# Tidying of declarations in the two-block kernel's build function: weight views, semaphores and tensor-engine helpers

A Trainium2 kernel in raw Bass, reviewed for correctness before it was run.

## The reference

~~~python
import jax, jax.numpy as jnp
from jax import lax
import numpy as np
D_MODEL = 1024
BATCH = 1
SEQ = 256
DEPTH = 1
N_META = 16
EPS = 1e-6
SB_HEADS = 8
SB_HEAD_DIM = D_MODEL // 16
SB_WIDTH = SB_HEADS * SB_HEAD_DIM
SB_BLOCK = 128
GLA_HEADS = 4
GLA_DV = D_MODEL // 8
GLA_DK = GLA_DV // 2
GLA_WIDTH = GLA_HEADS * GLA_DV
GLA_KW = GLA_HEADS * GLA_DK
GLA_GATE_RANK = 16
GLA_TAU = 16.0
GLA_CHUNK = 64
MIX_WIDTH = SB_WIDTH + GLA_WIDTH
IN_SPLITS = [SB_WIDTH, SB_WIDTH, SB_WIDTH, GLA_KW, GLA_KW, GLA_WIDTH, GLA_WIDTH, GLA_GATE_RANK]
IN_COLS = sum(IN_SPLITS)
PEER_HEADS = 8
PEER_NKEYS = 128
PEER_TOPK = 16
PEER_QDIM = 128
PEER_HALF = PEER_QDIM // 2
N_EXPERTS = PEER_NKEYS * PEER_NKEYS
PEER_BLOCK = 256
def rmsnorm(x, g):
    xf = x.astype(jnp.float32)
    y = xf * lax.rsqrt(jnp.mean(xf * xf, axis=-1, keepdims=True) + EPS)
    return (y * g.astype(jnp.float32)).astype(x.dtype)
def split_heads(t, n):
    b, l, _ = t.shape
    return t.reshape(b, l, n, -1).transpose(0, 2, 1, 3)
def merge_heads(t):
    b, h, l, d = t.shape
    return t.transpose(0, 2, 1, 3).reshape(b, l, h * d)
def sb_query_block(q_blk, q_pos, k, v):
    L = k.shape[2]
    z = jnp.einsum('bhqd,bhkd->bhqk', q_blk, k).astype(jnp.float32) * (SB_HEAD_DIM ** -0.5)
    mask = jnp.arange(L)[None, :] < q_pos[:, None]
    log_1m = jnp.where(mask, jax.nn.log_sigmoid(-z), 0.0)
    between = lax.cumsum(log_1m, axis=3, reverse=True) - log_1m
    a = jnp.where(mask, jnp.exp(jax.nn.log_sigmoid(z) + between), 0.0)
    return jnp.einsum('bhqk,bhkd->bhqd', a, v.astype(jnp.float32)).astype(v.dtype)
def stick_breaking_attention(q, k, v):
    b, h, L, d = q.shape
    n_real = L - N_META
    o_meta = sb_query_block(q[:, :, :N_META], jnp.arange(N_META), k, v)
    starts = N_META + jnp.arange(n_real // SB_BLOCK) * SB_BLOCK
    def body(start):
        qb = lax.dynamic_slice_in_dim(q, start, SB_BLOCK, axis=2)
        return sb_query_block(qb, start + jnp.arange(SB_BLOCK), k, v)
    o_real = lax.map(body, starts)
    o_real = jnp.moveaxis(o_real, 0, 2).reshape(b, h, n_real, d)
    return jnp.concatenate([o_meta, o_real], axis=2)
def gla_chunk(state, xs):
    q, k, v, lg = xs
    C = q.shape[2]
    bcum = jnp.cumsum(lg, axis=2)
    o_inter = jnp.einsum('bhtd,bhde->bhte', q * jnp.exp(bcum), state)
    causal = (jnp.arange(C)[:, None] >= jnp.arange(C)[None, :])[:, :, None]
    diff = bcum[:, :, :, None, :] - bcum[:, :, None, :, :]
    decay = jnp.where(causal, jnp.exp(jnp.where(causal, diff, 0.0)), 0.0)
    attn = jnp.einsum('bhtd,bhsd,bhtsd->bhts', q, k, decay)
    o = o_inter + jnp.einsum('bhts,bhse->bhte', attn, v)
    b_last = bcum[:, :, -1:, :]
    new_state = jnp.exp(b_last[:, :, 0, :])[..., None] * state + \
        jnp.einsum('bhsd,bhse->bhde', k * jnp.exp(b_last - bcum), v)
    return new_state, o
def gated_linear_attention(q, k, v, lg):
    out_dtype = v.dtype
    q, k, v, lg = (t.astype(jnp.float32) for t in (q, k, v, lg))
    b, h, L, dk = q.shape
    dv = v.shape[-1]
    n_real = L - N_META
    n_chunks = n_real // GLA_CHUNK
    state0 = jnp.zeros((b, h, dk, dv), jnp.float32)
    state, o_meta = gla_chunk(state0, (q[:, :, :N_META], k[:, :, :N_META], v[:, :, :N_META], lg[:, :, :N_META]))
    def to_chunks(t):
        return jnp.moveaxis(t[:, :, N_META:].reshape(b, h, n_chunks, GLA_CHUNK, t.shape[-1]), 2, 0)
    _, o_real = lax.scan(gla_chunk, state, (to_chunks(q), to_chunks(k), to_chunks(v), to_chunks(lg)))
    o_real = jnp.moveaxis(o_real, 0, 2).reshape(b, h, n_real, dv)
    return jnp.concatenate([o_meta, o_real], axis=2).astype(out_dtype)
def hybrid_mixer(hn, w_in, w_gate_up, b_gate_up, sb_norm_g, gla_norm_g, w_out):
    proj = hn @ w_in
    offsets = list(np.cumsum(IN_SPLITS)[:-1])
    sbq, sbk, sbv, gq, gk, gv, gr, glr = jnp.split(proj, offsets, axis=-1)
    sb_o = stick_breaking_attention(split_heads(sbq, SB_HEADS), split_heads(sbk, SB_HEADS),
                                    split_heads(sbv, SB_HEADS))
    sb_o = merge_heads(rmsnorm(sb_o, sb_norm_g.reshape(SB_HEADS, 1, SB_HEAD_DIM)))
    lg = jax.nn.log_sigmoid((glr @ w_gate_up + b_gate_up).astype(jnp.float32)) / GLA_TAU
    gla_o = gated_linear_attention(split_heads(gq, GLA_HEADS) * (GLA_DK ** -0.5),
                                   split_heads(gk, GLA_HEADS), split_heads(gv, GLA_HEADS),
                                   split_heads(lg, GLA_HEADS))
    gla_o = merge_heads(rmsnorm(gla_o, gla_norm_g.reshape(GLA_HEADS, 1, GLA_DV))) * jax.nn.silu(gr)
    return jnp.concatenate([sb_o, gla_o], axis=-1) @ w_out
def peer_ffn(hn, w_peer_q, sub_keys1, sub_keys2, expert_u, expert_v):
    b, L, d = hn.shape
    t = hn.reshape(b * L, d)
    T = t.shape[0]
    q = (t @ w_peer_q).reshape(T, PEER_HEADS, 2, PEER_HALF)
    s1 = jnp.einsum('thd,hkd->thk', q[:, :, 0], sub_keys1).astype(jnp.float32)
    s2 = jnp.einsum('thd,hkd->thk', q[:, :, 1], sub_keys2).astype(jnp.float32)
    v1, i1 = lax.top_k(s1, PEER_TOPK)
    v2, i2 = lax.top_k(s2, PEER_TOPK)
    cand = (v1[..., :, None] + v2[..., None, :]).reshape(T, PEER_HEADS, PEER_TOPK * PEER_TOPK)
    cidx = (i1[..., :, None] * PEER_NKEYS + i2[..., None, :]).reshape(T, PEER_HEADS, PEER_TOPK * PEER_TOPK)
    sc, pos = lax.top_k(cand, PEER_TOPK)
    eidx = jnp.take_along_axis(cidx, pos, axis=-1).reshape(T, PEER_HEADS * PEER_TOPK)
    gates = jax.nn.softmax(sc, axis=-1).reshape(T, PEER_HEADS * PEER_TOPK).astype(hn.dtype)
    n_blocks = -(-T // PEER_BLOCK)
    pad = n_blocks * PEER_BLOCK - T
    tb = jnp.pad(t, ((0, pad), (0, 0))).reshape(n_blocks, PEER_BLOCK, d)
    eb = jnp.pad(eidx, ((0, pad), (0, 0))).reshape(n_blocks, PEER_BLOCK, -1)
    gb = jnp.pad(gates, ((0, pad), (0, 0))).reshape(n_blocks, PEER_BLOCK, -1)
    def block(args):
        xt, e, g = args
        act = jax.nn.gelu(jnp.einsum('nkd,nd->nk', expert_u[e], xt), approximate=False)
        return jnp.einsum('nk,nkd->nd', g * act, expert_v[e])
    y = lax.map(block, (tb, eb, gb)).reshape(n_blocks * PEER_BLOCK, d)[:T]
    return y.reshape(b, L, d)
def first_inputs(seed: int = 0) -> dict:
    key = jax.random.key(seed)
    ks = jax.random.split(key, 20)
    n = jax.random.normal
    f = jnp.float32
    return {
        "x": n(ks[0], (BATCH, SEQ, D_MODEL), f),
        "meta_tokens": n(ks[1], (N_META, D_MODEL), f),
        "norm1_g": 1.0 + 0.02 * n(ks[2], (DEPTH, D_MODEL), f),
        "w_in": n(ks[3], (DEPTH, D_MODEL, IN_COLS), f) * D_MODEL ** -0.5,
        "w_gate_up": n(ks[4], (DEPTH, GLA_GATE_RANK, GLA_KW), f) * GLA_GATE_RANK ** -0.5,
        "b_gate_up": 0.1 * n(ks[5], (DEPTH, GLA_KW), f),
        "sb_norm_g": 1.0 + 0.02 * n(ks[6], (DEPTH, SB_WIDTH), f),
        "gla_norm_g": 1.0 + 0.02 * n(ks[7], (DEPTH, GLA_WIDTH), f),
        "w_out": n(ks[8], (DEPTH, MIX_WIDTH, D_MODEL), f) * MIX_WIDTH ** -0.5,
        "norm2_g": 1.0 + 0.02 * n(ks[9], (DEPTH, D_MODEL), f),
        "w_peer_q": n(ks[10], (DEPTH, D_MODEL, PEER_HEADS * PEER_QDIM), f) * D_MODEL ** -0.5,
        "sub_keys1": n(ks[11], (DEPTH, PEER_HEADS, PEER_NKEYS, PEER_HALF), f) * PEER_HALF ** -0.5,
        "sub_keys2": n(ks[12], (DEPTH, PEER_HEADS, PEER_NKEYS, PEER_HALF), f) * PEER_HALF ** -0.5,
        "expert_u": n(ks[13], (DEPTH, N_EXPERTS, D_MODEL), f) * D_MODEL ** -0.5,
        "expert_v": n(ks[14], (DEPTH, N_EXPERTS, D_MODEL), f) * PEER_HEADS ** -0.5,
        "norm_f_g": 1.0 + 0.02 * n(ks[15], (D_MODEL,), f),
    }
def first_block(x, meta_tokens, norm1_g, w_in, w_gate_up, b_gate_up, sb_norm_g, gla_norm_g, w_out,
              norm2_g, w_peer_q, sub_keys1, sub_keys2, expert_u, expert_v, norm_f_g):
    b = x.shape[0]
    meta = jnp.broadcast_to(meta_tokens.astype(x.dtype)[None], (b, N_META, x.shape[-1]))
    h = jnp.concatenate([meta, x], axis=1)
    for l in range(DEPTH):
        h = h + hybrid_mixer(rmsnorm(h, norm1_g[l]), w_in[l], w_gate_up[l], b_gate_up[l],
                             sb_norm_g[l], gla_norm_g[l], w_out[l])
        h = h + peer_ffn(rmsnorm(h, norm2_g[l]), w_peer_q[l], sub_keys1[l], sub_keys2[l],
                         expert_u[l], expert_v[l])
    return rmsnorm(h, norm_f_g)[:, N_META:]
N_HEADS = 8
HEAD_DIM = 128
ATTN_WIDTH = N_HEADS * HEAD_DIM
N_IDX_HEADS = 8
IDX_DIM = 64
TOPK_MAX = 256
CONV_WIDTH = D_MODEL
CONV_K = 3
D_FF = ((8 * D_MODEL // 3 + 255) // 256) * 256
Q_BLOCK = 128
IDX_SCALE = (N_IDX_HEADS ** -0.5) * (IDX_DIM ** -0.5)
_PROJ_SIZES = [ATTN_WIDTH, ATTN_WIDTH, ATTN_WIDTH,
               N_IDX_HEADS * IDX_DIM, IDX_DIM, N_IDX_HEADS,
               CONV_WIDTH, CONV_WIDTH, CONV_WIDTH,
               D_MODEL, D_MODEL]
PROJ_WIDTH = int(sum(_PROJ_SIZES))
PROJ_SPLITS = [int(s) for s in np.cumsum(_PROJ_SIZES)[:-1]]
def rmsnorm_2(x, g):
    xf = x.astype(jnp.float32)
    y = xf * lax.rsqrt(jnp.mean(xf * xf, axis=-1, keepdims=True) + EPS)
    return (y * g.astype(jnp.float32)).astype(x.dtype)
def dsa_attention(q, k, v, q_idx, k_idx, w_idx):
    b, l = q.shape[0], q.shape[1]
    topk = min(TOPK_MAX, l // 4)
    n_blk = -(-l // Q_BLOCK)
    lp = n_blk * Q_BLOCK
    def pad(a):
        return jnp.pad(a, [(0, 0), (0, lp - l)] + [(0, 0)] * (a.ndim - 2))
    q, k, v, q_idx, k_idx, w_idx = (pad(a) for a in (q, k, v, q_idx, k_idx, w_idx))
    key_pos = jnp.arange(lp)
    def to_blocks(a):
        return jnp.moveaxis(a.reshape((b, n_blk, Q_BLOCK) + a.shape[2:]), 1, 0)
    def one_block(args):
        q_b, qi_b, w_b, start = args
        q_pos = start + jnp.arange(Q_BLOCK)
        visible = key_pos[None, :] <= q_pos[:, None]
        rel = jax.nn.relu(jnp.einsum('bthd,bsd->bths', qi_b, k_idx).astype(jnp.float32))
        score = jnp.einsum('bths,bth->bts', rel, w_b.astype(jnp.float32) * IDX_SCALE)
        score = jnp.where(visible[None], score, -jnp.inf)
        _, sel = lax.top_k(score, topk)
        k_sel = jax.vmap(lambda kb, ib: kb[ib])(k, sel)
        v_sel = jax.vmap(lambda vb, ib: vb[ib])(v, sel)
        valid = sel <= q_pos[None, :, None]
        logits = jnp.einsum('bthd,btkhd->bthk', q_b, k_sel).astype(jnp.float32) * (HEAD_DIM ** -0.5)
        logits = jnp.where(valid[:, :, None, :], logits, -jnp.inf)
        p = jax.nn.softmax(logits, axis=-1).astype(v_sel.dtype)
        return jnp.einsum('bthk,btkhd->bthd', p, v_sel)
    starts = jnp.arange(n_blk) * Q_BLOCK
    out = lax.map(one_block, (to_blocks(q), to_blocks(q_idx), to_blocks(w_idx), starts))
    out = jnp.moveaxis(out, 0, 1).reshape(b, lp, N_HEADS, HEAD_DIM)
    return out[:, :l]
def short_conv(u, w):
    return lax.conv_general_dilated(
        u, w[:, None, :].astype(u.dtype), window_strides=(1,), padding=[(CONV_K - 1, 0)],
        dimension_numbers=('NWC', 'WIO', 'NWC'), feature_group_count=u.shape[-1])
def second_inputs(seed: int = 0) -> dict:
    key = jax.random.key(seed)
    ks = jax.random.split(key, 16)
    f32 = jnp.float32
    nrm = lambda k, shape, scale: (jax.random.normal(k, shape, f32) * scale)
    gain = lambda k: 1.0 + 0.02 * jax.random.normal(k, (DEPTH, D_MODEL), f32)
    return {
        "x": nrm(ks[0], (BATCH, SEQ, D_MODEL), 1.0),
        "meta_tokens": nrm(ks[1], (N_META, D_MODEL), 1.0),
        "norm_mix_g": gain(ks[2]),
        "w_in": nrm(ks[3], (DEPTH, D_MODEL, PROJ_WIDTH), D_MODEL ** -0.5),
        "w_attn_out": nrm(ks[4], (DEPTH, ATTN_WIDTH, D_MODEL), ATTN_WIDTH ** -0.5),
        "conv_w": nrm(ks[5], (DEPTH, CONV_K, CONV_WIDTH), CONV_K ** -0.5),
        "w_conv_out": nrm(ks[6], (DEPTH, CONV_WIDTH, D_MODEL), CONV_WIDTH ** -0.5),
        "w_out": nrm(ks[7], (DEPTH, D_MODEL, D_MODEL), D_MODEL ** -0.5),
        "norm_ffn_g": gain(ks[8]),
        "w_gate": nrm(ks[9], (DEPTH, D_MODEL, D_FF), D_MODEL ** -0.5),
        "w_up": nrm(ks[10], (DEPTH, D_MODEL, D_FF), D_MODEL ** -0.5),
        "w_down": nrm(ks[11], (DEPTH, D_FF, D_MODEL), D_FF ** -0.5),
        "norm_final_g": 1.0 + 0.02 * jax.random.normal(ks[12], (D_MODEL,), f32),
    }
def second_block(x, meta_tokens, norm_mix_g, w_in, w_attn_out, conv_w, w_conv_out, w_out,
              norm_ffn_g, w_gate, w_up, w_down, norm_final_g):
    b = x.shape[0]
    meta = jnp.broadcast_to(meta_tokens[None].astype(x.dtype), (b, N_META, x.shape[-1]))
    h = jnp.concatenate([meta, x], axis=1)
    l = h.shape[1]
    for i in range(DEPTH):
        a = rmsnorm_2(h, norm_mix_g[i])
        proj = a @ w_in[i]
        q, k, v, qi, ki, wi, cu, cb, cc, ga, gb = jnp.split(proj, PROJ_SPLITS, axis=-1)
        y_attn = dsa_attention(q.reshape(b, l, N_HEADS, HEAD_DIM),
                               k.reshape(b, l, N_HEADS, HEAD_DIM),
                               v.reshape(b, l, N_HEADS, HEAD_DIM),
                               qi.reshape(b, l, N_IDX_HEADS, IDX_DIM), ki, wi)
        y_attn = y_attn.reshape(b, l, ATTN_WIDTH) @ w_attn_out[i]
        y_conv = (cb * short_conv(cc * cu, conv_w[i])) @ w_conv_out[i]
        mixed = jax.nn.sigmoid(ga) * y_attn + jax.nn.sigmoid(gb) * y_conv
        h = h + mixed @ w_out[i]
        f = rmsnorm_2(h, norm_ffn_g[i])
        h = h + (jax.nn.silu(f @ w_gate[i]) * (f @ w_up[i])) @ w_down[i]
    out = rmsnorm_2(h, norm_final_g)
    return out[:, N_META:]
def setup_inputs(seed=0):
    out = dict(first_inputs(seed))
    for name, value in second_inputs(seed + 1).items():
        if name != "x":
            out[name + "_2"] = value
    return out
def reference(
    x, meta_tokens, norm1_g, w_in, w_gate_up, b_gate_up, sb_norm_g, gla_norm_g, w_out, norm2_g,
    w_peer_q, sub_keys1, sub_keys2, expert_u, expert_v, norm_f_g, meta_tokens_2, norm_mix_g_2,
    w_in_2, w_attn_out_2, conv_w_2, w_conv_out_2, w_out_2, norm_ffn_g_2, w_gate_2, w_up_2,
    w_down_2, norm_final_g_2,
):
    x = first_block(
        x, meta_tokens, norm1_g, w_in, w_gate_up, b_gate_up, sb_norm_g, gla_norm_g, w_out,
        norm2_g, w_peer_q, sub_keys1, sub_keys2, expert_u, expert_v, norm_f_g,
    )
    return second_block(
        x, meta_tokens_2, norm_mix_g_2, w_in_2, w_attn_out_2, conv_w_2, w_conv_out_2, w_out_2,
        norm_ffn_g_2, w_gate_2, w_up_2, w_down_2, norm_final_g_2,
    )
_drawn_inputs = setup_inputs
def setup_inputs(seed=0):
    import zlib
    import numpy as np
    out = dict(_drawn_inputs(seed))
    spreads = {}
    factors = {'norm_ffn_g_2': 4.068, 'norm_final_g_2': 2.824}
    for name, (base, spread) in spreads.items():
        noise = np.random.default_rng([zlib.crc32(name.encode()), seed]).standard_normal(out[name].shape)
        drawn = base * np.exp(spread * noise) if base else spread * noise
        out[name] = __import__('jax').numpy.asarray(drawn.astype(out[name].dtype))
    for name, factor in factors.items():
        out[name] = (out[name] * factor).astype(out[name].dtype)
    return out
~~~

## The kernel before

This version passed the check below.

Parts that the change does not touch are left out, as marked.

~~~python
import math
from contextlib import ExitStack
import numpy as np
import concourse.bass as bass
from concourse import mybir
F32 = mybir.dt.float32
F32R = mybir.dt.float32r
BF16 = mybir.dt.bfloat16
U32 = mybir.dt.uint32
ALU = mybir.AluOpType
ACT = mybir.ActivationFunctionType
AX = mybir.AxisListType
P = 128
D = 1024
C = D // P
META = 16
REAL = 256
T = META + REAL
EPS = 1e-6
SB_HEADS, SB_DIM = 8, 64
GLA_HEADS, GLA_DK, GLA_DV = 4, 64, 128
GLA_RANK, GLA_TAU = 16, 16.0
SUB = 16
SUBS = REAL // SUB
KEY_BUFS = 4
CLAMP = 40.0
PH, NKEYS, TOPK = 8, 128, 16
SLOTS = PH * TOPK
GROUP = 8
HALF_KEYS = NKEYS // 2
HEADS, HEAD_DIM = 8, 128
IDX_HEADS, IDX_DIM = 8, 64
KEEP = min(256, T // 4)
IDX_SCALE = (IDX_HEADS ** -0.5) * (IDX_DIM ** -0.5)
CONV_K = 3
D_FF = ((8 * D // 3 + 255) // 256) * 256
FF = D_FF // P
NEG = -(2.0 ** 100)
TAKEN = -(2.0 ** 127)
COLS = 128
BLOCK = 1024
RING = 4
LEAD = 2
def stages():
    counts = [("w_in_features", 16), ("w_in_values", 8), ("w_out", 8), ("w_peer_q", 8),
              ("expert_u", NKEYS), ("expert_v", NKEYS), ("w_in_2_features", 44),
              ("w_in_2_values", 8), ("w_in_2_gates", 16), ("w_conv_out_2", 8), ("w_attn_out_2", 8), ("w_out_2", 8),
              ("w_gate_up_2", 2 * D_FF // COLS), ("w_down_2", D_FF // COLS)]
    first, at = {}, 0
    for name, n in counts:
        first[name] = at
        at += n
    return first, dict(counts), at
FIRST, COUNT, BLOCKS = stages()
SMALL = {}
_at = 0
for _name, _n in (("glr", C * GLA_RANK), ("meta_2", C * META), ("gate_up", GLA_HEADS * GLA_DK), ("norm1", C), ("norm2", C),
                  ("norm_f", C), ("norm_mix", C), ("norm_ffn", C), ("norm_final", C), ("sb_norm", 4),
                  ("gla_norm", 4), ("b_gate", 2), ("conv", CONV_K * C)):
    SMALL[_name] = (_at, _n)
    _at += _n
SMALL_COLS = _at
KEYS_COLS = PH * NKEYS
KIWI_COLS = C * (2 * IDX_DIM + IDX_HEADS)
TILE0 = {}
_at = 0
for _name, _n in (("w_in_features", 16), ("w_in_values", 12), ("w_out", 8), ("w_peer_q", 8),
                  ("expert_u", NKEYS), ("w_in_2_features", 44), ("w_in_2_values", 12),
                  ("w_in_2_gates", 16), ("w_conv_out_2", 8), ("w_attn_out_2", 8), ("w_out_2", 8), ("w_gate_up_2", 2 * FF)):
    TILE0[_name] = _at
    _at += _n
BANKS = 4
def build(nc, stream, small_dram, keys_dram, kiwi_dram, x_dram, out_dram):
    with ExitStack() as ctx:
        def sb(name, shape, dt=F32):
            return ctx.enter_context(nc.sbuf_tensor(name, shape, dt))
        def sem(name):
            return ctx.enter_context(nc.semaphore(name))
        ps = ctx.enter_context(nc.psum_tensor("ps", [P, 8, 512], F32))
        work = sb("work", [P, NKEYS * REAL])
        ring = sb("ring", [P, RING, BLOCK])
        res = sb("res", [P, C, T])
        w_hi = sb("w_hi", [P, RING, BLOCK], F32R)
        w_lo = sb("w_lo", [P, RING, BLOCK], F32R)
        x_hi = sb("x_hi", [P, C * T], F32R)
        x_lo = sb("x_lo", [P, C * T], F32R)
        small = sb("small", [P, SMALL_COLS])
        ones = sb("ones", [P, P])
        eps = sb("eps", [P, 1])
        zeros = sb("zeros", [P, P])
        ident = sb("ident", [P, P])
        iota = sb("iota", [P, NKEYS])
        onehot1 = sb("onehot1", [P, 2, 3, HALF_KEYS, GROUP], BF16)
        onehot2 = sb("onehot2", [P, 2, NKEYS, GROUP], BF16)
        iota_rows = sb("iota_rows", [P, NKEYS, GROUP], BF16)
        slots = sb("slots", [P, 5, REAL], BF16)
        spare = sb("spare", [P, 2 * T])
        var, rstd = spare[:, 0:T], spare[:, T:2 * T]
        gate_rest, gate_f = spare[:, 0:REAL], spare[:, REAL:2 * REAL]
        def tokens_of(x, n):
            return x[:, 0:C * n].rearrange("p (c t) -> p c t", c=C)
        x_parts = {n: (tokens_of(x_hi, n), tokens_of(x_lo, n)) for n in (T, REAL)}
        def view(name):
            at, n = SMALL[name]
            return small[:, at:at + n]
        glr_w = view("glr").rearrange("p (c n) -> p c n", c=C)
        meta_2 = view("meta_2").rearrange("p (c t) -> p c t", c=C)
        gate_up_w = view("gate_up")
        conv_w = view("conv").rearrange("p (k c) -> p k c", k=CONV_K)
        one_at = {}
        def carve(sizes, offsets=None):
            at, parts = 0, {}
            for name, n in sizes:
                parts[name] = work[:, at:at + n]
                if offsets is not None:
                    offsets[name] = at
                at += n
            assert at <= NKEYS * REAL, at
            return parts
        W = 3 * P
        one = carve([("feat", 16 * T), ("ones_t", T), ("vtok", 3 * D), ("kbd", 4 * P), ("vbd", 512),
                     ("tri", P), ("bdtri", P), ("rep", P), ("win", 2 * P), ("blk64", P), ("hide", W), ("keep", W),
                     ("bdm", 512), ("zm", 9 * W), ("soft", 2 * W), ("sp", 2 * W), ("glrT", T),
                     ("gx", 2 * T), ("gl", 2 * T), ("nb", 2 * T), ("dq", 2 * REAL),
                     ("ke", KEY_BUFS * T), ("kt", KEY_BUFS * T), ("A", 4 * W), ("A0", 4 * REAL),
                     ("sqh", D), ("rh", 2 * D), ("mix", C * REAL), ("sil", 4 * REAL), ("keys", KEYS_COLS), ("sq", C * T)],
                    one_at)
        feat = one["feat"].rearrange("p (n t) -> p n t", n=16)
        vtok = one["vtok"].rearrange("p (k n) -> p k n", k=3)
        kbd = one["kbd"].rearrange("p (n t) -> p n t", n=4)
        zm = one["zm"].rearrange("p (h n) -> p h n", h=9)
        soft = one["soft"].rearrange("p (h n) -> p h n", h=2)
        sp_ = one["sp"].rearrange("p (h n) -> p h n", h=2)
        gx = one["gx"].rearrange("p (j t) -> p j t", j=2)
        gl = one["gl"].rearrange("p (j t) -> p j t", j=2)
        bcum = gl
        nb = one["nb"].rearrange("p (j t) -> p j t", j=2)
        dq = one["dq"].rearrange("p (j t) -> p j t", j=2)
        qbd_flat = work[:, one_at["soft"]:one_at["soft"] + 4 * REAL]
        qbd = qbd_flat.rearrange("p (j i e s) -> p j i e s", j=2, i=SUBS, e=2)
        ke = one["ke"].rearrange("p (n t) -> p n t", n=KEY_BUFS)
        kt = one["kt"].rearrange("p (n t) -> p n t", n=KEY_BUFS)
        rh = one["rh"].rearrange("p (k n) -> p k n", k=2)
        A = one["A"].rearrange("p (h n) -> p h n", h=4)
        A0 = one["A0"].rearrange("p (h n) -> p h n", h=4)
        mix = one["mix"].rearrange("p (c t) -> p c t", c=C)
        sil = one["sil"].rearrange("p (c t) -> p c t", c=4)
        keys_w = one["keys"].rearrange("p (h k) -> p h k", h=PH)
        sq1 = one["sq"]
        act_store = work[:, :].rearrange("p (i t) -> p i t", i=NKEYS)
        base = HALF_KEYS * REAL
        route = {}
        for name, n in (("qp", PH * REAL), ("sc", 16 * 256), ("tv", 256), ("pos", 256), ("ix", 512),
                        ("af", 256), ("bf", 256), ("eq", 2048), ("i1", 256), ("i2", 256), ("gate", 256),
                        ("row1", 256), ("sum", 16), ("rsum", 16), ("v", 32), ("cand", 256), ("ixf", 512),
                        ("pi", 256)):
            route[name] = work[:, base:base + n]
            base += n
        assert base <= NKEYS * REAL
        qp = route["qp"].rearrange("p (h t) -> p h t", h=PH)
        sc = route["sc"].rearrange("p (c n) -> p c n", c=16)
        two = carve([("feat2", 60 * T), ("v2", 3 * D), ("kidup", T), ("wi", 16), ("score", 2 * T),
                     ("rel", 2 * T), ("selb", 2 * T), ("top8", 16), ("vis", 144), ("lm", 2 * T), ("pr", 2 * T),
                     ("stat", 4 * 16), ("pT", 2 * W), ("ya", C * REAL), ("yc", C * REAL),
                     ("yco", C * REAL)])
        kiwi_w = two["ya"][:, 0:KIWI_COLS].rearrange("p (c n) -> p c n", c=C)
        feat2 = two["feat2"].rearrange("p (n t) -> p n t", n=60)
        v2 = two["v2"].rearrange("p (k n) -> p k n", k=3)
        score = two["score"].rearrange("p (t n) -> p t n", t=2)
        rel = two["rel"].rearrange("p (t n) -> p t n", t=2)
        selb = two["selb"].rearrange("p (t n) -> p t n", t=2)
        lm = two["lm"].rearrange("p (t n) -> p t n", t=2)
        pr = two["pr"].rearrange("p (t n) -> p t n", t=2)
        pT = two["pT"].rearrange("p (t n) -> p t n", t=2)
        ya = two["ya"].rearrange("p (c t) -> p c t", c=C)
        yc = two["yc"].rearrange("p (c t) -> p c t", c=C)
        yco = two["yco"].rearrange("p (c t) -> p c t", c=C)
        QI, CU, CC, CB, KF, QF, GA, GB = 0, *range(4, 60, 8)
        ffa = carve([("ffa", FF * REAL), ("sg", 2 * REAL), ("outT", C * REAL)])
        hidden = ffa["ffa"].rearrange("p (n t) -> p n t", n=FF)
        sg = ffa["sg"].rearrange("p (n t) -> p n t", n=2)
        outT = ffa["outT"].rearrange("p (c t) -> p c t", c=C)
        sq_late = work[:, NKEYS * REAL - C * T:]
        landed = [sem(f"landed{i}") for i in range(RING)]
        block_begun, w_hi_ready, w_lo_ready = sem("block_begun"), sem("w_hi_ready"), sem("w_lo_ready")
        x_hi_ready, x_lo_ready = sem("x_hi_ready"), sem("x_lo_ready")
        keys_landed, kiwi_landed = sem("keys_landed"), sem("kiwi_landed")
        x_landed = [sem(f"x_landed{i}") for i in range(4)]
        small_landed, stored = sem("small_landed"), sem("stored")
        zeroed, consts = sem("zeroed"), sem("consts")
        vec_step, act_step, pool_step = sem("vec_step"), sem("act_step"), sem("pool_step")
        tile_ready = sem("tile_ready")
        tile_taken = [sem(f"tile_taken{i}") for i in range(BANKS)]
        squares_ready, folded, sum_ready, root_ready, normed = (
            sem(n) for n in ("squares_ready", "folded", "sum_ready", "root_ready", "normed"))
        glr_ready, glr_taken, gate_logits_ready, gate_biased, gate_soft, decay_ready = (
            sem(n) for n in ("glr_ready", "glr_taken", "gate_logits_ready", "gate_biased",
                             "gate_soft", "decay_ready"))
        kbd_ready, z0_ready, z_ready, z_taken, soft_ready, sp_ready, s_ready, d_ready, a_ready = (
            sem(n) for n in ("kbd_ready", "z0_ready", "z_ready", "z_taken", "soft_ready", "sp_ready",
                             "s_ready", "d_ready", "a_ready"))
        vbd_ready, sb_out_ready, sb_mixed, pe_used_sp = (
            sem(n) for n in ("vbd_ready", "sb_out_ready", "sb_mixed", "pe_used_sp"))
        z0_taken, qbd_zeroed = sem("z0_taken"), sem("qbd_zeroed")
        head_sq, head_sum, head_logged, head_rooted = (
            sem(n) for n in ("head_sq", "head_sum", "head_logged", "head_rooted"))
        q_exp_in, q_exp, q_decayed, k_exp, k_decayed, k_used = (
            sem(n) for n in ("q_exp_in", "q_exp", "q_decayed", "k_exp", "k_decayed", "k_used"))
        gla_masked, gla_meta_taken, gla_out_ready, silu_ready, gla_mixed = (
            sem(n) for n in ("gla_masked", "gla_meta_taken", "gla_out_ready", "silu_ready", "gla_mixed"))
        residual, meta_values_ready = sem("residual"), sem("meta_values_ready")
        key_scores_ready, key_scores_taken, tops_shifted, tops_exp, routed, slots_ready, slots_taken = (
            sem(n) for n in ("key_scores_ready", "key_scores_taken", "tops_shifted", "tops_exp", "routed",
                             "slots_ready", "slots_taken"))
        keys_matched, onehots_ready, gates_ready, gates_applied, y_ready = (
            sem(n) for n in ("keys_matched", "onehots_ready", "gates_ready", "gates_applied", "y_ready"))
        kiwi_ready, kiwi_taken, idx_ready, idx_taken, selected = (
            sem(n) for n in ("kiwi_ready", "kiwi_taken", "idx_ready", "idx_taken", "selected"))
        logits_ready, masked_ready, probs_ready, probs_scaled, probs_turned, turned_taken = (
            sem(n) for n in ("logits_ready", "masked_ready", "probs_ready", "probs_scaled",
                             "probs_turned", "turned_taken"))
        attn_ready, attn_taken, conv_ready, sigmoid_ready, conv_gated, mixed_ready = (
            sem(n) for n in ("attn_ready", "attn_taken", "conv_ready", "sigmoid_ready", "conv_gated",
                             "mixed_ready"))
        vis_ready = sem("vis_ready")
        ACTS0 = 2 * 3
        X_MIX = (ACTS0 + NKEYS) // 2
        X_CONV, X_ATTN, X_MIXED, X_FFN = X_MIX + 1, X_MIX + 2, X_MIX + 3, X_MIX + 4
        HIDDEN0 = 2 * (X_FFN + 1)
        def split_hi(act, b, turn=None):
            if b >= BLOCKS:
                return
            t, k = (0, b % RING) if turn is None else (turn, b % RING)
            act.wait_ge(landed[k], t * 16 + 16 * (b // RING + 1))
            if turn is not None or b >= RING:
                act.wait_ge(block_begun, t * RING + (b - RING + 2))
            nc.scalar.activation(w_hi[:, k, :], ring[:, k, :], ACT.Copy).then_inc(w_hi_ready, 1)
        def split_lo(dve, b, turn=None):
            if b >= BLOCKS:
                return
            t, k = (0, b % RING) if turn is None else (turn, b % RING)
            dve.wait_ge(w_hi_ready, t * RING + (b + 1))
            nc.vector.tensor_tensor(w_lo[:, k, :], ring[:, k, :], w_hi[:, k, :].bitcast(F32),
                                    ALU.subtract).then_inc(w_lo_ready, 1)
        def operand_hi(act, n, src, ready, value, each=1, halves=(0, 1)):
            tokens = src.shape[2]
            for half in halves:
                if ready is not None:
                    act.wait_ge(ready, value + each * half)
                c = slice(4 * half, 4 * half + 4)
                nc.scalar.activation(x_parts[tokens][0][:, c, :], src[:, c, :], ACT.Copy).then_inc(x_hi_ready, 1)
        def operand_lo(dve, n, src, halves=(0, 1)):
            tokens = src.shape[2]
            for half in halves:
                dve.wait_ge(x_hi_ready, 2 * n + half + 1)
                c = slice(4 * half, 4 * half + 4)
                nc.vector.tensor_tensor(x_parts[tokens][1][:, c, :], src[:, c, :],
                                        x_parts[tokens][0][:, c, :].bitcast(F32),
                                        ALU.subtract).then_inc(x_lo_ready, 1)
        def bank_is_free(eng, g, turn=None):
            if turn is not None:
                eng.wait_ge(tile_taken[g % BANKS], turn + g // BANKS)
            elif g >= BANKS:
                eng.wait_ge(tile_taken[g % BANKS], g // BANKS)
        def tile_is_taken(eng, g):
            eng.wait_ge(tile_taken[g % BANKS], g // BANKS + 1)
        def tiles_are_taken(eng, g):
            for bank in range(BANKS):
                eng.wait_ge(tile_taken[bank], (g - bank + BANKS - 1) // BANKS)
        def norm_bank(k):
            return 2 if k in (2, 5) else 7
        def bank_of(g):
            return ps[:, g % BANKS, :]
        block = ctx.enter_context(nc.Block())
        @block.sync
        def _(sp):
            for piece in range(4):
                sp.dma_start(res[:, 2 * piece:2 * piece + 2, :].rearrange("p c t -> p (c t)"),
                             x_dram[:, 2 * T * piece:2 * T * (piece + 1)]).then_inc(x_landed[piece], 16)
            sp.dma_start(small[:, :], small_dram).then_inc(small_landed, 16)
            for b in range(RING):
                sp.dma_start(ring[:, b, :], stream[b]).then_inc(landed[b], 16)
            sp.dma_start(one["keys"], keys_dram).then_inc(keys_landed, 16)
            with sp.Fori(1, BLOCKS // RING) as i:
                for k in range(RING):
                    sp.wait_ge(w_lo_ready, i * RING + (k + 1 - RING))
                    sp.dma_start(ring[:, k, :], stream[i * RING + k]).then_inc(landed[k], 16)
            for b in range(BLOCKS // RING * RING, BLOCKS):
                sp.wait_ge(w_lo_ready, b + 1 - RING)
                sp.dma_start(ring[:, b % RING, :], stream[b]).then_inc(landed[b % RING], 16)
            for half in range(2):
                sp.wait_ge(normed, 2 * 5 + half + 1)
                part = slice(half * 4 * REAL, (half + 1) * 4 * REAL)
                sp.dma_start(out_dram[:, part], outT.rearrange("p c t -> p (c t)")[:, part]).then_inc(stored, 16)
            sp.wait_ge(stored, 32)
        @block.gpsimd
        def _(pool):
            g = nc.gpsimd
            for tile, value in ((ones[:, :], 1.0), (eps[:, :], EPS), (one["ones_t"], 1.0), (zeros[:, :], 0.0), (ident[:, :], 0.0),
                                (one["tri"], 1.0), (one["rep"], 0.0), (one["bdtri"], 1.0), (one["win"], 0.0),
                                (one["blk64"], 1.0), (one["hide"], 0.0), (one["keep"], 1.0),
                                (one["bdm"], 1.0), (one["kbd"], 0.0)):
                g.memset(tile, value).then_inc(zeroed, 1)
            pool.wait_ge(zeroed, 14)
            g.iota(iota[:, :], [[1, NKEYS]], base=0, channel_multiplier=0,
                   allow_small_or_imprecise_dtypes=True).then_inc(consts, 1)
            g.affine_select(out=ident[:, :], in_=ident[:, :], compare_op=ALU.not_equal, fill=1.0, base=0,
                            pattern=[[-1, P]], channel_multiplier=1).then_inc(consts, 1)
            g.affine_select(out=one["tri"], in_=one["tri"], compare_op=ALU.is_ge, fill=0.0, base=0,
                            pattern=[[-1, P]], channel_multiplier=1).then_inc(consts, 1)
            v = one["rep"][0:META, :].rearrange("p (h m) -> p h m", m=META)
            g.affine_select(out=v, in_=v, compare_op=ALU.not_equal, fill=1.0, base=0,
                            pattern=[[0, P // META], [-1, META]], channel_multiplier=1).then_inc(consts, 1)
            g.memset(one["win"][:, P - META:P], 1.0).then_inc(consts, 1)
            for name, fill, off in (("keep", 0.0, 0), ("hide", NEG, -1)):
                for at, n in ((0, 2 * P), (2 * P, P)):
                    v = one[name][:, at:at + n]
                    g.affine_select(out=v, in_=v, compare_op=ALU.is_ge, fill=fill, base=off,
                                    pattern=[[1, n]], channel_multiplier=-1).then_inc(consts, 1)
            for n, (name, groups, size, inner) in enumerate((("bdtri", 8, META, META), ("blk64", 2, 64, 64),
                                                             ("bdm", 8, META, 64))):
                v = one[name].rearrange("p (g n) -> p g n", g=groups)
                g.affine_select(out=v, in_=v, compare_op=ALU.is_ge, fill=0.0, base=size - 1,
                                pattern=[[size, groups], [0, inner]],
                                channel_multiplier=-1).then_inc(pool_step, 1)
                pool.wait_ge(pool_step, n + 1)
                g.affine_select(out=v, in_=v, compare_op=ALU.is_ge, fill=0.0, base=0,
                                pattern=[[-size, groups], [-1 if name == "bdtri" else 0, inner]],
                                channel_multiplier=1).then_inc(consts, 1)
            pool.wait_ge(d_ready, 9)
            g.memset(qbd_flat, 0.0).then_inc(qbd_zeroed, 1)
            pool.wait_ge(y_ready, 1)
            g.memset(two["vis"], 0.0).then_inc(pool_step, 1)
            pool.wait_ge(pool_step, 4)
            g.affine_select(out=two["vis"], in_=two["vis"], compare_op=ALU.is_ge, fill=NEG, base=META,
                            pattern=[[-1, META + P]], channel_multiplier=1).then_inc(vis_ready, 1)
            pool.wait_ge(sigmoid_ready, 1)
            for n in range(C):
                tile_is_taken(pool, TILE0["w_conv_out_2"] + n)
                g.tensor_tensor(yco[:, n, :], yco[:, n, :], feat2[:, GB + n, META:],
                                ALU.mult).then_inc(conv_gated, 1)
        CONSTS = 12
        GLR_AFTER = 4
        @block.tensor
        def _(pe):
            mm = nc.tensor.matmul
            def norm(k, tokens):
                pe.wait_ge(folded, k + 1)
                mm(ps[:, norm_bank(k), 0:tokens], ones[:, 0:P], var[:, 0:tokens], start=True,
                   stop=True).then_inc(sum_ready, 1)
            def parts_ready(b, turn=0):
                pe.wait_ge(w_lo_ready, turn * RING + (b + 1))
            def operand_ready(n):
                pe.wait_ge(x_lo_ready, 2 * n + 2)
            def column_block(b, g, tokens, turn=0, tile_turn=None, owed=False, operand=None):
                parts_ready(b, turn)
                bank_is_free(pe, g, tile_turn)
                k, (xh, xl), out = b % RING, x_parts[tokens], bank_of(g)[:, 0:tokens]
                products = [(c, part) for c in range(C) for part in ("hh", "hl")] + [(c, "lh") for c in range(C)]
                if operand is not None:
                    products = [(c, part) for part in ("hh", "lh", "hl") for c in range(C)]
                for n, (c, part) in enumerate(products):
                    w = w_lo if part == "lh" else w_hi
                    x = xl if part == "hl" else xh
                    if operand is not None and c % 4 == 0 and part != "lh":
                        pe.wait_ge(x_hi_ready if part == "hh" else x_lo_ready, 2 * operand + c // 4 + 1)
                    last = mm(out, w[:, k, c * P:(c + 1) * P], x[:, c, :], start=n == 0, stop=n == 3 * C - 1)
                    if n == 0 or n == 1 and owed:
                        last.then_inc(block_begun, 1)
                last.then_inc(tile_ready, 1)
            def columns(name, tokens, operand, owed=False):
                b0, g0, n = FIRST[name], TILE0[name], COUNT[name]
                looped = n // RING if n > 4 * RING else 0
                if looped:
                    for k in range(RING):
                        column_block(b0 + k, g0 + k, tokens, operand=operand if k == 0 else None)
                    with pe.Fori(1, looped) as i:
                        for k in range(RING):
                            column_block(b0 + k, g0 + k, tokens, i, i)
                for k in range(looped * RING, n):
                    column_block(b0 + k, g0 + k, tokens, owed=owed and k == 0, operand=operand if k == 0 else None)
            def value_blocks(name, between=None):
                xh, xl = x_parts[T]
                for n in range(COUNT[name] // 2):
                    b, g = FIRST[name] + 2 * n, TILE0[name] + 3 * n
                    k = b % RING
                    parts_ready(b + 1)
                    for j in range(3):
                        bank_is_free(pe, g + j)
                        out = bank_of(g + j)[:, 0:2 * COLS].rearrange("p (k n) -> p k n", k=2)
                        at = META + (j - 1) * P if j else 0
                        for c in range(C):
                            hi = w_hi[:, k:k + 2, c * P:(c + 1) * P]
                            lo = w_lo[:, k:k + 2, c * P:(c + 1) * P]
                            i = mm(out, xh[:, c, at:at + P], hi, start=c == 0, stop=False)
                            if c == j == 0:
                                i.then_inc(block_begun, 1)
                            i = mm(out, xh[:, c, at:at + P], lo, start=False, stop=False)
                            if c == j == 0 and n:
                                i.then_inc(block_begun, 1)
                            last = mm(out, xl[:, c, at:at + P], hi, start=False, stop=c == C - 1)
                        last.then_inc(tile_ready, 1)
                        if between is not None:
                            between(3 * n + j)
            pe.wait_ge(zeroed, 14)
            norm(0, T)
            pe.wait_ge(normed, 2)
            pe.wait_ge(small_landed, 16)
            xn = tokens_of(sq1, T)
            for n in range(16):
                column_block(n, n, T, operand=0 if n == 0 else None)
                if n == GLR_AFTER:
                    for c in range(C):
                        last = mm(ps[0:GLA_RANK, 6, 0:T], glr_w[:, c, :], xn[:, c, :], start=c == 0,
                                  stop=c == C - 1)
                    last.then_inc(glr_ready, 1)
            pe.wait_ge(consts, CONSTS)
            pe.wait_ge(glr_taken, 1)
            for j in range(2):
                last = mm(ps[:, 4 + j, 0:T], gate_up_w[0:GLA_RANK, j * P:(j + 1) * P],
                          one["glrT"][0:GLA_RANK, :], start=True, stop=True)
            last.then_inc(gate_logits_ready, 1)
            def meta_scores():
                pe.wait_ge(kbd_ready, 1)
                for p in range(4):
# ... lines 426 to 454 left out
            def stick_breaking(step):
                if step == 0:
                    pe.wait_ge(gate_biased, 2)
                    tiles_are_taken(pe, TILE0["w_in_values"])
                    head_scores(0)
# ... lines 460 to 560 left out
            def row_block(b, turn=0, n=0):
                parts_ready(b, turn)
                pe.wait_ge(x_lo_ready, turn * RING + (n + 1))
                k = b % RING
                xh, xl = xh4[:, k * REAL:(k + 1) * REAL], xl4[:, k * REAL:(k + 1) * REAL]
# ... lines 566 to 594 left out
            for t in range(2):
                for c in range(C):
                    last = mm(ps[:, 5, 8 * t:8 * t + 8], xn[:, c, META + P * t:META + P * t + P],
                              kiwi_w[:, c, P:P + IDX_HEADS], start=c == 0, stop=c == C - 1)
            last.then_inc(kiwi_ready, 1)
            for n in range(16):
                t, h = n // 8, n % 8
                if n % 2 == 0:
                    column_block(b0 + 4 + n // 2, g0 + 4 + n // 2, T)
                if n == 0:
                    tiles_are_taken(pe, g0 + 4)
                    pe.wait_ge(kiwi_taken, 2)
                elif n > 1:
                    pe.wait_ge(idx_taken, n - 1)
                seen = META + P * (t + 1)
                rows = slice(64 * (h % 2), 64 * (h % 2) + 64)
                mm(ps[:, 4 + n % 2, 0:seen], feat2[rows, QI + h // 2, META + P * t:META + P * t + P],
                   two["kidup"][rows, 0:seen], start=True, stop=True).then_inc(idx_ready, 1)
            with pe.Fori(3, 11) as i:
                for k in range(RING):
# ... lines 615 to 647 left out
            b0, g0 = FIRST["w_in_2_gates"], TILE0["w_in_2_gates"]
            pe.wait_ge(idx_taken, 16)
            attention_scores(0)
            for n in range(18):
# ... lines 652 to 680 left out
        def _(act):
# ... lines 682 to 714 left out
            for n in range(16):
# ... lines 716 to 718 left out
                if n == GLR_AFTER:
                    act.wait_ge(glr_ready, 1)
                    a(one["glrT"][0:GLA_RANK, :], ps[0:GLA_RANK, 6, 0:T], ACT.Copy).then_inc(glr_taken, 1)
            tiles_are_taken(act, TILE0["w_in_values"])
            a(sil, feat[:, 12:16, META:], ACT.Silu).then_inc(silu_ready, 1)
            nc.scalar.preload_act_table_set("natural_log_exp_and_others")
            act.wait_ge(gate_biased, 2)
            link(a(gl, gx, ACT.Abs))
            link(a(gl, gl, ACT.Exp, scale=-1.0))
            a(gl, gl, ACT.Ln, bias=1.0).then_inc(gate_soft, 1)
            def softness(n, cols):
                if n < 8:
# ... lines 731 to 851 left out
            ahead(b0 + 4)
            act.wait_ge(kiwi_ready, 1)
            a(two["kidup"], ps[:, 4, 0:T], ACT.Copy).then_inc(kiwi_taken, 1)
            a(two["wi"], ps[:, 5, 0:16], ACT.Copy, scale=IDX_SCALE).then_inc(kiwi_taken, 1)
            for n in range(4, 12):
                if n > 4:
# ... lines 858 to 947 left out
        def _(dve):
# ... lines 949 to 998 left out
            for n in range(16):
                ahead(n)
                if n % 2:
                    take(n, feat[:, n, :], T)
            dve.wait_ge(gate_logits_ready, 1)
            bg = SMALL["b_gate"][0]
            for j in range(2):
                ts(gx[:, j, :], ps[:, 4 + j, 0:T], small[:, bg + j:bg + j + 1], None, ALU.add).then_inc(gate_biased, 1)
            tiles_are_taken(dve, 16)
            for h in range(8):
# ... lines 1009 to 1048 left out
            tt(one["vbd"], ps[:, 6, :], one["bdm"], ALU.mult).then_inc(vbd_ready, 1)
            dve.wait_ge(gate_soft, 1)
            link(stt(gx, gx, 0.0, gl, ALU.min, ALU.subtract))
            for j in range(2):
# ... lines 1053 to 1121 left out
            R = route
# ... lines 1123 to 1231 left out
            def row_operand(src, n, b, turn=None):
                k, t = b % RING, 0 if turn is None else turn
                dve.wait_ge(x_hi_ready, t * RING + (n + 1))
                part = slice(k * REAL, (k + 1) * REAL)
                tt(x_lo[:, part], src, x_hi[:, part].bitcast(F32), ALU.subtract).then_inc(x_lo_ready, 1)
                ahead(b, turn)
            dve.wait_ge(slots_taken, 2)
# ... lines 1239 to 1278 left out
            for n in range(5):
                ahead(b0 + n)
            dve.wait_ge(kiwi_taken, 2)
            dve.wait_ge(vis_ready, 1)
            for t in range(2):
                seen = META + P * (t + 1)
                for h in range(IDX_HEADS):
                    n = 8 * t + h
                    if n % 2 == 0 and n:
                        ahead(b0 + 4 + n // 2)
                    dve.wait_ge(idx_ready, n + 1)
                    out = score[:, t, 0:seen] if h == 0 else rel[:, n % 2, 0:seen]
                    ts(out, ps[:, 4 + n % 2, 0:seen], 0.0, two["wi"][:, n:n + 1], ALU.max,
                       ALU.mult).then_inc(idx_taken, 1)
                    dve.wait_ge(idx_taken, n + 1)
                    if h:
                        link(tt(score[:, t, 0:seen], score[:, t, 0:seen], out, ALU.add))
# ... lines 1296 to 1299 left out
            for t in range(2):
# ... lines 1301 to 1311 left out
                link(tt(part, part, two["vis"], ALU.add))
            at = SMALL["conv"][0]
            u = feat2[:, CU:CU + 8, :]
            for c in range(C):
                ahead(b)
                b += 1
                if c == 0:
                    tiles_are_taken(dve, g0 + CB + 8)
                w = [small[:, at + C * k + c:at + C * k + c + 1] for k in range(CONV_K)]
                link(tt(u[:, c, :], u[:, c, :], feat2[:, CC + c, :], ALU.mult))
                link(ts(yc[:, c, :], u[:, c, META:], w[2], None, ALU.mult))
                for k in (1, 0):
                    off = META - (CONV_K - 1) + k
                    link(stt(yc[:, c, :], u[:, c, off:off + REAL], w[k], yc[:, c, :], ALU.mult, ALU.add))
                i = tt(yc[:, c, :], yc[:, c, :], feat2[:, CB + c, META:], ALU.mult)
# ... lines 1327 to 1397 left out
def kernel(**inputs):
# ... lines 1399 to 1430 left out
    parts = {
# ... lines 1432 to 1437 left out
        "b_gate": a["b_gate_up"][0].reshape(2, P).T,
        "conv": a["conv_w_2"][0].reshape(CONV_K * C, P).T,
    }
    small = np.concatenate([parts[k].reshape(P, n) for k, (_, n) in SMALL.items()], axis=1)
# ... lines 1442 to 1448 left out
    dram = {k: nc.dram_tensor(f"in_{k}", v.shape, F32, kind="ExternalInput").ap() for k, v in arrays.items()}
    out = nc.dram_tensor("out_dram", (P, C * REAL), F32, kind="ExternalOutput").ap()
# ... lines 1451 to 1455 left out
~~~

## The change

The change trims the declarations of `build` to the names that the engine programs use. It drops a rearranged view of the convolution weights, two semaphores from two groups that are unpacked together, and a small wait helper in the tensor-engine program. The instruction streams, buffers, waits and increments of every engine are meant to stay as they were.

~~~diff
--- before.py
+++ after.py
@@ -105,9 +105,8 @@
             return small[:, at:at + n]
         glr_w = view("glr").rearrange("p (c n) -> p c n", c=C)
         meta_2 = view("meta_2").rearrange("p (c t) -> p c t", c=C)
         gate_up_w = view("gate_up")
-        conv_w = view("conv").rearrange("p (k c) -> p k c", k=CONV_K)
         one_at = {}
         def carve(sizes, offsets=None):
             at, parts = 0, {}
             for name, n in sizes:
@@ -192,11 +191,11 @@
         tile_ready = sem("tile_ready")
         tile_taken = [sem(f"tile_taken{i}") for i in range(BANKS)]
         squares_ready, folded, sum_ready, root_ready, normed = (
             sem(n) for n in ("squares_ready", "folded", "sum_ready", "root_ready", "normed"))
-        glr_ready, glr_taken, gate_logits_ready, gate_biased, gate_soft, decay_ready = (
+        glr_ready, glr_taken, gate_logits_ready, gate_biased, gate_soft = (
             sem(n) for n in ("glr_ready", "glr_taken", "gate_logits_ready", "gate_biased",
-                             "gate_soft", "decay_ready"))
+                             "gate_soft"))
         kbd_ready, z0_ready, z_ready, z_taken, soft_ready, sp_ready, s_ready, d_ready, a_ready = (
             sem(n) for n in ("kbd_ready", "z0_ready", "z_ready", "z_taken", "soft_ready", "sp_ready",
                              "s_ready", "d_ready", "a_ready"))
         vbd_ready, sb_out_ready, sb_mixed, pe_used_sp = (
@@ -213,10 +212,10 @@
             sem(n) for n in ("key_scores_ready", "key_scores_taken", "tops_shifted", "tops_exp", "routed",
                              "slots_ready", "slots_taken"))
         keys_matched, onehots_ready, gates_ready, gates_applied, y_ready = (
             sem(n) for n in ("keys_matched", "onehots_ready", "gates_ready", "gates_applied", "y_ready"))
-        kiwi_ready, kiwi_taken, idx_ready, idx_taken, selected = (
-            sem(n) for n in ("kiwi_ready", "kiwi_taken", "idx_ready", "idx_taken", "selected"))
+        kiwi_ready, kiwi_taken, idx_ready, idx_taken = (
+            sem(n) for n in ("kiwi_ready", "kiwi_taken", "idx_ready", "idx_taken"))
         logits_ready, masked_ready, probs_ready, probs_scaled, probs_turned, turned_taken = (
             sem(n) for n in ("logits_ready", "masked_ready", "probs_ready", "probs_scaled",
                              "probs_turned", "turned_taken"))
         attn_ready, attn_taken, conv_ready, sigmoid_ready, conv_gated, mixed_ready = (
@@ -349,10 +348,8 @@
                 mm(ps[:, norm_bank(k), 0:tokens], ones[:, 0:P], var[:, 0:tokens], start=True,
                    stop=True).then_inc(sum_ready, 1)
             def parts_ready(b, turn=0):
                 pe.wait_ge(w_lo_ready, turn * RING + (b + 1))
-            def operand_ready(n):
-                pe.wait_ge(x_lo_ready, 2 * n + 2)
             def column_block(b, g, tokens, turn=0, tile_turn=None, owed=False, operand=None):
                 parts_ready(b, turn)
                 bank_is_free(pe, g, tile_turn)
                 k, (xh, xl), out = b % RING, x_parts[tokens], bank_of(g)[:, 0:tokens]
~~~

## The check

The check is the build for the chip, then a run in the instruction-level simulator with its race detector on. The run must end, and the outputs must be finite and agree with the reference within bounds. The ways it can end:

A. it passes
B. a data race: two accesses to the same memory (SBUF, PSUM or DRAM) that nothing orders, a PSUM bank conflict among them
C. a semaphore race: a wait that different increments can meet, or an increment or clear that is not ordered with a wait and can change what the wait sees
D. deadlock or hang: instructions wait on each other for ever, whether the build finds the cycle, the simulator stops, or the run times out
E. NaN or inf turns up in an output or on the way
F. wrong values: finite, but they differ from the reference by more than the check allows
G. a read of memory that was never written or still holds another tile's data, or an access out of bounds
H. the build refuses the kernel: no space, an operand or instruction that the hardware rules do not allow, or a check of the builder such as low-precision accumulation
I. the chip stops the program with an error

## The review, before the run

The diff emits no instruction and removes none in the lines shown. It deletes four names: `conv_w`, `decay_ready`, `selected` and `operand_ready`. It can therefore fail in three ways: a deleted name is still used, an unpacking no longer matches its list, or the allocation of semaphores matters.

**Unpacking.** The gate group now binds `glr_ready, glr_taken, gate_logits_ready, gate_biased, gate_soft` and iterates over five strings in the same order. The index group binds `kiwi_ready, kiwi_taken, idx_ready, idx_taken` and iterates over four, again in order. No target receives a semaphore meant for another. The closing `"gate_soft"))` still ends a tuple of five strings.

**`operand_ready`.** It waited for `x_lo_ready >= 2 * n + 2`. `column_block` has its own waits when `operand` is given. In the `hh` and `hl` passes, at c = 0 and c = 4, it waits for `2 * operand + c // 4 + 1`, on `x_hi_ready` and `x_lo_ready` respectively. The last of these is 2 * operand + 2, the same value. The `lh` pass reads the high activation part that `hh` already waited for. `columns` passes `operand` to its first block, and the opening loop passes `operand=0 if n == 0`. `row_block` waits on `x_lo_ready` itself. No visible call uses the helper.

**`conv_w`.** The view only reshaped `small`. The convolution builds its scalars directly: `w = [small[:, at + C * k + c:at + C * k + c + 1] for k in range(CONV_K)]`. The `SMALL` layout and the host packing of `"conv"` are unchanged.

**`decay_ready`.** The visible gate chain does not use it.
- `glr_ready` has one increment and one wait for 1.
- `glr_taken` has one increment and one wait for 1.
- `gate_logits_ready` is incremented once, on the second matmul, and waited for at 1.
- `gate_biased` gets two increments, and the scalar and tensor engines wait for 2.
- `gate_soft` gets one increment, and the vector engine waits for 1 before the `stt` that reads `gl`.

The later decay hand-offs have their own semaphores, such as `q_exp_in`, `q_exp` and `k_exp`, which stay declared.

**`selected`.** The visible index chain does not use it either.
- `kiwi_ready` gets one increment, after both token groups.
- `kiwi_taken` gets two, and both consumers wait for 2.
- `idx_ready` and `idx_taken` each reach 16.
- The tensor engine reuses bank `4 + n % 2` after `idx_taken >= n - 1`, which means score n - 2 has been taken.
- It waits for 16 before `attention_scores(0)`.

The selection mask stays on the vector engine up to the masked logits, which `masked_ready` covers.

**Allocation.** `build` declared 100 semaphores before and declares 98 now, against the 256 on the core that the Trainium skill's overview gives, of which some are reserved. Later semaphores may get other numbers, but the code refers to them only through their handles, so no wait changes meaning.

**Memory and numerics.** No `sb`, `carve` or `psum_tensor` call changed. SBUF offsets, PSUM banks, dtypes, the hi/lo split products and the order of summation are those of the version that passed. An ordering edge would be lost only if a surviving instruction had used a deleted semaphore, and such a use would raise a Python name error while the kernel is built.

**Least trusted place.** The omitted stretches deserve the least trust, above all lines 1053 to 1121 (gated-attention decay) and 1296 to 1311 (top-k selection). A leftover `decay_ready` or `selected` would sit there. The change is said not to touch them, and the visible producers and consumers around them are complete without the deleted names. A stray use would stop the build, so the remaining risk belongs to H.

Chances: A 96%, B 0.5%, C 0.5%, D 0.5%, E 0.2%, F 0.4%, G 0.2%, H 1.6%, I 0.1%.

Forecast: A

## The result

The version passed the check.

## Which parts matter

Each of these was run through the same check:

- the change without its part at lines 109 to 109 (from `conv_w = view("conv").rearrange("p (k c) -> p k c", k=CONV_K)`) of the kernel before: passed the check
- the change without its part at lines 217 to 218 (from `kiwi_ready, kiwi_taken, idx_ready, idx_taken, selected = (`) of the kernel before: passed the check
- the change without its part at lines 353 to 354 (from `def operand_ready(n):`) of the kernel before: passed the check

## Why

The change removes four names: `conv_w`, `decay_ready`, `selected` and `operand_ready`. It also shortens the two unpackings that bound two of them. Apart from the wait inside the deleted helper, no shown line that issues an instruction, a wait or an increment differs, so as far as the code is shown the program stays ordered as it was in the version that passed.

**Unpackings.** The gate group binds five names to five strings and the index group binds four to four. Each string passes through `sem(n)` and makes one separate semaphore. Had a target been dropped without its string, or the reverse, Python would have refused the unpacking during the build. That slip was not run.

**Names that might still be used.** An evaluated use of a deleted name that nothing else binds would raise a name error while the kernel is built. The version was built and passed, so no such use lies on a path that the build takes. This covers the omitted lines that the build executes, including the gated-attention and top-k stretches. It does not cover a helper that is never called or a branch that is never taken.

**`operand_ready`.** The helper holds one wait, `pe.wait_ge(x_lo_ready, 2 * n + 2)`, and emits it only when called. Defining it and never calling it adds nothing. What protects the operand is in `column_block`:

`pe.wait_ge(x_hi_ready if part == "hh" else x_lo_ready, 2 * operand + c // 4 + 1)`

- In the `hh` pass this waits at c = 0 and c = 4 for `x_hi_ready` of 2 * operand + 1 and then 2 * operand + 2.
- In the `hl` pass it waits at the same two places for the same values of `x_lo_ready`.
- The `lh` pass reads the high activation part that `hh` has already waited for.

Deleting this line instead would have removed the shown waits that order `column_block`'s reads of `x_hi` and `x_lo` after their writes. That was not run.

**`conv_w`.** This was a rearranged view of `small`, with no storage of its own. The convolution takes its scalars straight from `small`, in the line `w = [small[:, at + C * k + c:at + C * k + c + 1] for k in range(CONV_K)]`. The table `SMALL`, its offsets and the host's packing of `"conv"` are unchanged.

**`decay_ready` and `selected`.** The shown hand-offs around them are complete without them.

- `gate_biased` gets two increments from the loop over `j`, and its consumers wait for 2.
- `gate_soft` gets one and is waited for at 1.
- `kiwi_taken` gets two, and both consumers wait for 2.
- From n = 2, score n on the tensor engine waits for `idx_taken` of n - 1, which means score n - 2 has left the bank `4 + n % 2`.

**Allocation.** The declarations make 100 semaphores before and 98 after, below the 256 on the core stated in the Trainium skill's overview, of which some are reserved. Semaphores declared later may get other numbers, but the code shown names them only through their handles. No tensor allocation changed.

**The runs with a part left out.** Restoring `conv_w`, restoring `selected` (99 semaphores) or restoring `operand_ready` each passed. None of these three removals is needed for the pass or harmful to it. `decay_ready` was not restored alone. It is judged by the whole version, which passed without it, and by the version before, which passed with it.

The evidence does not settle whether the emitted programs are identical bit for bit, since neither program was printed. Nor does it show how semaphores are numbered.

## On a chip

No run on a chip is shown. Nothing shown suggests that this change behaves differently there, since it leaves the printed instructions and buffers alone and the one wait it removes sits in a helper that the build does not call. For the kernel as a whole, the skill page on ScalarE activations measures `exp` off by up to 165 ULP, so values near a tie at the expert top-k selection, which comes after `exp`, could order differently on a chip if the simulator's `exp` differs; that was not run.

## The review in hindsight

The forecast was right. The deciding step was the statement that a surviving use of a deleted semaphore "would raise a Python name error while the kernel is built". It reduced the change to a question of names and put the remaining risk in H. The existing waits in `column_block` and the counts around the removed semaphores were also worked out correctly, as was the count of 100 declarations falling to 98.

One remark was right but went further than the argument needed: "No target receives a semaphore meant for another." Each call of `sem(n)` makes its own semaphore, so a reordered string would only have changed a label. What had to agree was the number of targets and strings, and that every name still in use was bound.

## What to carry to other kernels

When a change only removes declarations, compare both sides of each shortened unpacking, then search for every deleted name in all engine programs. If nothing else binds the name, a leftover use on a path that the build executes stops the build, so it shows itself there and not as a race; check that no other scope binds it. For a removed wait helper, check that it had no callers and find the inline wait that protects the same data, with its numbers. Also check whether a removed view owned storage: `conv_w` did not, so no offset moved.
